# Two conditioned transformer layers with four attention mixers and an MLP

A Trainium2 kernel in Tile, and a series of changes to it. Each change is traced through the code, then its result is given.

`layer_stack` runs `DEPTH` = 2 layers on activations kept transposed as eight [128, 512] tiles in `X["x"]`; each layer is an `attention_layer` with four mixers of four heads, followed by an `mlp_layer`. `Weights` streams the weight blocks through rotating slots and splits them into high and low F32R parts, and TensorE accumulates the partial products in PSUM banks from `psA`, `psT`, `psO` and `psS`. In `softmax`, TensorE writes scores, VectorE adds the bias, negates and takes the row minimum into `nm`, ScalarE takes Exp with row sums in `den`, and `normalise` scales the rows on one of three engines. Each head's product with the values is put off as a `tail` behind the next head's scores. Tile orders conflicting accesses and hands out slots at first writes.

## The inputs

The reference program's inputs, by name, type and shape:

~~~text
x: float32 [1, 512, 1024]
c: float32 [1, 1024]
norm_mix_g: float32 [2, 1024]
norm_mlp_g: float32 [2, 1024]
w_ada: float32 [2, 1024, 6144]
b_ada: float32 [2, 6144]
w_in: float32 [2, 1024, 2284]
w_out: float32 [2, 1024, 1024]
swa_sinks: float32 [2, 4]
mla_q_norm_g: float32 [2, 192]
mla_kv_norm_g: float32 [2, 128]
mla_w_uq: float32 [2, 192, 384]
mla_w_ukv: float32 [2, 128, 512]
nsa_cmp_pos_k: float32 [2, 32, 64]
nsa_cmp_pos_v: float32 [2, 32, 64]
nsa_cmp_k_w1: float32 [2, 2048, 128]
nsa_cmp_k_w2: float32 [2, 128, 64]
nsa_cmp_v_w1: float32 [2, 2048, 128]
nsa_cmp_v_w2: float32 [2, 128, 64]
w_up: float32 [2, 1024, 4096]
w_down: float32 [2, 4096, 1024]
final_norm_g: float32 [1024]
~~~

## The kernel

This version passes the check below. Parts that the changes do not touch are left out, as marked.

~~~python
import math
from contextlib import ExitStack
import numpy as np
import concourse.bass as bass
import concourse.tile as tile
from concourse import mybir
from concourse._compat import with_exitstack
F32 = mybir.dt.float32
F32R = mybir.dt.float32r
AF = mybir.ActivationFunctionType
ALU = mybir.AluOpType
AX = mybir.AxisListType
PSUM = bass.MemoryType.PSUM
P = 128
S = 512
D = 1024
KT = D // P
NADA = 1
AHEAD = (1, 3, 2, 1, 0, 0)
LAHEAD = (2, 3, 2, 1, 0, 0)
PRELOAD = 2
NSPLIT = 3
KPOOL = 5
NJ0 = 1
NSTART = 5
NOUT = (1, 1, 2, 1, 1, 0, 0, 0)
DEPTH = 2
NQ = S // P
NEG = -1e30
TINY = 1e-30
EPS = 1e-6
BIGPOS = 3.0e38
VL = 103
OFF_NMIX, OFF_NMLP, OFF_BADA, OFF_QG, OFF_KVG, OFF_POS, OFF_SINK = 0, 8, 16, 64, 66, 67, 99
OFF_FIN = DEPTH * VL
OFF_C = OFF_FIN + 8
NV = OFF_C + 8
MLA_SCALE = 96 ** -0.5
GELU_K = math.sqrt(2.0 / math.pi)
def wbytes_views(raw, k, n):
    return raw[:, 0 : k * n].rearrange("p (k n) -> p k n", k=k)
class Weights:
# ... lines 43 to 50 left out
    def add(self, ap, k, n, split=True, rows=P):
        self.src.append((ap, k, n, split, rows, self.pool_lo))
    def _load(self):
        i = self.n_load
        ap, k, n, split, rows, _ = self.src[i]
        raw = self.raw_pool.tile([P, 1024], F32, tag="raw", name=f"raw{i}")
# ... lines 57 to 60 left out
    def _split(self):
# ... lines 62 to 66 left out
        if split:
            pool, nb = self.other_pool.get(i, (self.hl_pool, None))
            hi = pool.tile([P, 1024], F32R, tag="whi", name=f"whi{i}", bufs=nb)
            lo = pool.tile([P, 1024], F32R, tag="wlo", name=f"wlo{i}", bufs=nb)
# ... lines 71 to 82 left out
    def get(self):
        i = self.n_get
        self.n_get += 1
        while self.n_load < min(len(self.src), i + 1 + self.load_ahead):
            self._load()
        while self.n_split < min(len(self.src), i + 1 + self.split_ahead):
            self._split()
        return self.parts.pop(i)
@with_exitstack
def layer_stack(ctx: ExitStack, tc: tile.TileContext, a, out):
    nc = tc.nc
    cons = ctx.enter_context(tc.tile_pool(name="cons", bufs=1))
    rawp = ctx.enter_context(tc.tile_pool(name="rawp", bufs=4))
    hlp = ctx.enter_context(tc.tile_pool(name="hlp", bufs=4))
    hsp = ctx.enter_context(tc.tile_pool(name="hsp", bufs=16))
    smp = ctx.enter_context(tc.tile_pool(name="smp", bufs=2))
    wkp = ctx.enter_context(tc.tile_pool(name="wkp", bufs=2))
    xp = ctx.enter_context(tc.tile_pool(name="xp", bufs=1))
    psA = ctx.enter_context(tc.tile_pool(name="psA", bufs=3, space=PSUM))
    psT = ctx.enter_context(tc.tile_pool(name="psT", bufs=2, space=PSUM))
    psO = ctx.enter_context(tc.tile_pool(name="psO", bufs=1, space=PSUM))
    psS = None
    def mmbank(name):
        return psA.tile([P, 512], F32, tag="mm", name=name)
    def tmp_tile(name):
        return wkp.tile([P, S], F32, tag="tmp", name=name, bufs=4)
    vecs = cons.tile([P, NV], F32, name="vecs")
    nc.sync.dma_start(vecs, a["vecs"])
    X = {}
    dram = ctx.enter_context(tc.tile_pool(name="dram", bufs=1, space=bass.MemoryType.DRAM))
    xsave = dram.tile([P, KT, S], F32, name="xsave")
    ident = cons.tile([P, P], F32, name="ident")
    ones = cons.tile([P, 1], F32, name="ones")
    nc.gpsimd.memset(ones, 1.0)
    ones64 = cons.tile([P, 1], F32, name="ones64")
    nc.gpsimd.memset(ones64, 0.0)
    nc.gpsimd.memset(ones64[0:64], 1.0)
    mhalf = cons.tile([P, 8], F32, name="mhalf")
    nc.gpsimd.memset(mhalf, -0.5)
    cs = cons.tile([P, S], F32, name="cs")
    maskL = cons.tile([P, S], F32, name="maskL")
    cbias = cons.tile([P, 16, 32], F32, name="cbias")
    cmask = cons.tile([P, 4, 4], F32, name="cmask")
    bmask = cons.tile([P, 4], F32, name="bmask")
    csum = cons.tile([P, 32], F32, name="csum")
    nc.sync.dma_start(ident, a["ident"])
    def load_consts():
        nc.sync.dma_start(cs, a["cs"])
        nc.sync.dma_start(maskL, a["maskL"])
        nc.sync.dma_start(cbias, a["cbias"])
        nc.sync.dma_start(cmask, a["cmask"])
        nc.sync.dma_start(bmask, a["bmask"])
        nc.sync.dma_start(csum, a["csum"])
    def load_x(src, queue):
        v = xp.tile([P, KT // 2, S], F32, tag="V", name="x")
        tiles = [v[:, k, :] for k in range(KT // 2)]
        for k in (0, 2):
            queue.dma_start(v[:, k : k + 2, :], src[:, k : k + 2, :])
        for k in range(KT // 2, KT):
            tiles.append(xp.tile([P, S], F32, tag="KL", name="x", bufs=4))
            queue.dma_start(tiles[k], src[:, k, :])
        X["x"] = tiles
    cact = cons.tile([P, KT], F32, name="cact")
    cv = vecs[:, OFF_C : OFF_C + KT]
    ce = smp.tile([P, KT], F32, name="ce")
    nc.scalar.activation(ce, cv, AF.Exp, scale=-1.0)
    nc.vector.tensor_scalar_add(ce, ce, 1.0)
    nc.vector.reciprocal(ce, ce)
    nc.vector.tensor_tensor(cact, cv, ce, op=ALU.mult)
    cb = cons.tile([P, D], F32, name="cb")
    mod = [cons.tile([P, 6, KT], F32, name=f"mod{l}") for l in range(DEPTH)]
    W = Weights(nc, rawp, hlp, 3, 3)
    def ada_cols(w, l, part, m, cv=cb):
        off = l * VL + OFF_BADA + 8 * part + m
        last["ada"] = nc.vector.tensor_tensor_reduce(
            out=w, in0=cv, in1=w, scale=1.0, scalar=vecs[:, off : off + 1],
            op0=ALU.mult, op1=ALU.add, accum_out=mod[l][:, part, m : m + 1],
        )
    def ada_start(pool, m, cv):
        raw = pool.tile([P, 2, 1024], F32, tag="ada0", name="ada0", bufs=4)
        for part in (1, 0):
            nc.sync.dma_start(raw[:, part, :], a["wadaP"][m, :, part, :])
            ada_cols(raw[:, part, :], 0, part, m, cv)
# ... lines 166 to 169 left out
    def ada_step(n=1, after=None):
        for _ in range(n):
# ... lines 172 to 174 left out
            if ada_state["pool"] is None:
                raw = rawp.tile([P, 1024], F32, tag="raw", name="adaw")
            else:
                raw = ada_state["pool"].tile([P, 1024], F32, tag="adaw", name="adaw", bufs=2)
# ... lines 179 to 186 left out
    HALVES = ((0, H2), (H2, S))
    ENDS = ((0, H2), (H2, H2 + P), (H2 + P, S))
    class Sums:
        def __init__(self):
            self.acc = wkp.tile([P, S], F32, tag="sqacc", name="sqacc", bufs=1)
            self.begun = False
        def add(self, k, c=slice(0, S)):
# ... lines 194 to 196 left out
            else:
                sq = psT.tile([P, S], F32, tag="pt", name="sq")
                nc.scalar.activation(sq[:, c], X["x"][k][:, c], AF.Square)
                nc.vector.tensor_tensor(self.acc[:, c], self.acc[:, c], sq[:, c], op=ALU.add)
    def rstd_cols(ps, n, scale_cols):
        v = smp.tile([P, 8], F32, tag="rsv", name="rsv")
        for c0, c1, sc in scale_cols:
            nc.vector.tensor_scalar(
                v[:, c0:c1], ps[:, c0:c1], sc, EPS, op0=ALU.mult, op1=ALU.add
            )
        r = smp.tile([P, 8], F32, tag="rs", name="rs")
        last["pow"] = nc.gpsimd.tensor_tensor(r[:, 0:n], v[:, 0:n], mhalf[:, 0:n], op=ALU.pow)
        return r
    def bcast_cols(ps, r, c0, n):
        for j in range(n):
            nc.tensor.matmul(
                ps[:, j * P : (j + 1) * P],
                r[:, c0 + j : c0 + j + 1].to_broadcast([P, P]), ident,
                start=True, stop=True,
            )
    def sbank(name):
        return psS.tile([P, 512], F32, tag="sc", name=name)
    class Rows:
        def __init__(self, sums, parts):
            self.sums, self.parts, self.got = sums, parts, {}
        def cols(self, i):
            return slice(*self.parts[i])
        def sum(self, i):
            t0, t1 = self.parts[i]
            ps = sbank("rsb")
            n = (t1 - t0) // P
            for j in range(n):
                js = slice(t0 + j * P, t0 + (j + 1) * P)
                nc.tensor.matmul(
                    ps[:, 256 + j : 257 + j], self.sums.acc[:, js], ones, start=True, stop=True
                )
            self.got[i] = ps, rstd_cols(ps[:, 256 : 256 + n], n, [(0, n, 1.0 / D)]), n
        def row(self, i):
            ps, r, n = self.got.pop(i)
            bcast_cols(ps, r, 0, n)
            return ps[:, 0 : n * P]
    def norm_cols(l, goff, psc):
        gs = smp.tile([P, KT], F32, tag="gs", name="gs")
# ... lines 240 to 244 left out
    def norm_tile(hh, k, c, rsb, gk, shk):
        t = psT.tile([P, 512], F32, tag="pt", name="ht")[:, 0 : c.stop - c.start]
# ... lines 247 to 252 left out
    def h_tiles(pool, tag, bufs):
        return [
            tuple(pool.tile([P, S], F32R, tag=tag, name=f"h{x}", bufs=bufs) for x in ("hi", "lo"))
            for _ in range(KT)
        ]
    class Norm(Rows):
        def __init__(self, sums, l, goff, psh, psc, pool, tag, bufs):
            super().__init__(sums, HALVES)
            self.l, self.psh = l, psh
            self.mk = lambda: h_tiles(pool, tag, bufs)
            self.gs = lambda: norm_cols(l, goff, psc)
            self.hh = None
        def tiles(self, i):
            rsb = self.row(i)
            if self.hh is None:
                self.hh = self.mk()
                self.gcols = self.gs()
            for k in range(KT):
                norm_tile(
                    self.hh, k, self.cols(i), rsb, self.gcols[:, k : k + 1],
                    mod[self.l][:, self.psh, k : k + 1],
                )
    class Final(Rows):
        def __init__(self, sums):
            super().__init__(sums, ENDS)
        def tiles(self, i):
            rsb = self.row(i)
            c = self.cols(i)
            w = c.stop - c.start
            n = S // w
            for k0 in range(0, KT, n):
                y = tmp_tile("y").rearrange("p (k t) -> p k t", k=n)
                for k in range(k0, k0 + n):
                    nc.vector.scalar_tensor_tensor(
                        y[:, k - k0, :], X["x"][k][:, c], vecs[:, OFF_FIN + k : OFF_FIN + k + 1],
                        rsb, op0=ALU.mult, op1=ALU.mult,
                    )
                nc.sync.dma_start(out[:, k0 : k0 + n, c], y)
    def mm3(ps, w, h, k, first, last, c=slice(0, S)):
        wh, wl = w
        hh, hl = h
        nc.tensor.matmul(ps, wh[:, k, :], hh[:, c], start=first, stop=False)
        nc.tensor.matmul(ps, wh[:, k, :], hl[:, c], start=False, stop=False)
        nc.tensor.matmul(ps, wl[:, k, :], hh[:, c], start=False, stop=last)
    HEAD = 3
    def proj_head(norm, evacs, step=None):
# ... lines 299 to 302 left out
        for i in range(2):
            for k in range(KT):
                for g in range(len(evacs)):
                    mm3(pss[g][:, norm.cols(i)], ws[g], hs[k], k, k == 0, k == KT - 1, norm.cols(i))
                if i == 0 and k == 1:
                    norm.sum(1)
                if i == 0 and k == 5:
                    norm.tiles(1)
        for g, f in enumerate(evacs):
            f(pss[g])
            if step is not None:
                step()
        proj_T(hs, rest, step, sbank)
    def proj_T(hs, evacs, step=None, bank=mmbank):
        for f in evacs:
# ... lines 318 to 322 left out
            f(ps)
            if step is not None:
                step()
    def proj_x(ks, l, part, norm, save=False):
        def update(ps, m, c):
            last["dve"] = nc.vector.scalar_tensor_tensor(
                X["x"][m][:, c], ps, mod[l][:, part, m : m + 1], X["x"][m][:, c], op0=ALU.mult, op1=ALU.add
            )
            if save and c.stop == S:
                nc.sync.dma_start(xsave[:, m, :], X["x"][m])
        n_full = KT if norm is None else KT - HEAD
        for m in range(n_full):
            w = W.get()
            ps = sbank("px") if part == 2 and m == 3 else mmbank("px")
            for i, k in enumerate(ks):
                mm3(ps, w, ks[k], k, i == 0, i == KT - 1)
            update(ps, m, slice(0, S))
            if norm is not None:
                norm.sums.add(m)
            if l == 0:
# ... lines 343 to 347 left out
        for i in range(n):
            c = norm.cols(i)
            for g in range(HEAD):
# ... lines 351 to 358 left out
                if i and g == 1:
                    norm.tiles(i - 1)
    def split(hi, lo, src, scale=None):
        nc.scalar.activation(hi, src, AF.Copy)
        last["dve"] = nc.vector.tensor_tensor(lo, src, hi.bitcast(F32), op=ALU.subtract)
    def attention_layer(l, n1, finish):
# ... lines 365 to 387 left out
        with ExitStack() as es:
            mp = es.enter_context(tc.tile_pool(name=f"mp{l}", bufs=1))
            if l == 0:
                with tc.tile_pool(name="start", bufs=1) as pool:
# ... lines 392 to 394 left out
            qp = es.enter_context(tc.tile_pool(name=f"qp{l}", bufs=1))
            sp = es.enter_context(tc.tile_pool(name=f"sp{l}", bufs=2))
            o_tiles = [None] * 8
            def otile(i):
                if o_tiles[i] is None:
                    o_tiles[i] = mp.tile([P, S], F32, tag="o", name=f"o{i}", bufs=4)
                return o_tiles[i]
            def cw1_tile(g):
                t = qp.tile([P, 8, P], F32, tag="bias", name="cw1", bufs=2)
                nc.sync.dma_start(t, a["cw1"][l, 0, :, 8 * g : 8 * g + 8, :])
                return t
            def bias_tile(name, h0, n=2, w=512):
                t = qp.tile([P, n, w], F32, tag="bias", name=name, bufs=2)
                nc.sync.dma_start(t, a[name][:, h0 : h0 + n, :])
                return t
            def q_evac(dst, i):
                def f(ps):
                    for h in range(2):
                        q = qp.tile([P, S], F32R, tag="Q", name="q", bufs=6)
                        r, o = slice(64 * h, 64 * h + 64), slice(64 - 64 * h, 128 - 64 * h)
                        nc.scalar.activation(q[r], ps[r], AF.Copy, scale=0.125)
                        nc.vector.scalar_tensor_tensor(
                            q[o], ps[r], 0.125, q[r].bitcast(F32), op0=ALU.mult, op1=ALU.subtract
                        )
                        dst[2 * i + h] = q
                return f
            def k_evac(dst, i):
                def f(ps):
                    for h in range(2):
                        kh = qp.tile([P, S], F32R, tag="KH", name="kh", bufs=6)
                        r, o = slice(64 * h, 64 * h + 64), slice(64 - 64 * h, 128 - 64 * h)
                        nc.scalar.activation(kh[r], ps[r], AF.Copy)
                        nc.scalar.activation(kh[o], ps[r], AF.Copy)
                        if i == 0:
                            kl = xp.tile([P, S], F32R, tag="KL", name="kl", bufs=4)
                        else:
                            kl = mp.tile([P, S], F32R, tag="m", name="kl", bufs=8)
                        nc.vector.tensor_tensor(kl[r], ps[r], kh[r].bitcast(F32), op=ALU.subtract)
                        nc.gpsimd.tensor_copy(kl[o], kl[r].bitcast(F32))
                        dst[2 * i + h] = (kh, kl)
                return f
            def v_evac(v, j, ps, nh):
                src = ps[:, 0 : 64 * nh].rearrange("p (h d) -> p h d", h=nh)
                nc.scalar.activation(v[:, j, :, 0, :], src, AF.Copy)
                nc.vector.tensor_tensor(
                    v[:, j, :, 1, :], src, v[:, j, :, 0, :].bitcast(F32), op=ALU.subtract
                )
            def proj_N(ncols, step, evac, js_=range(NQ), ws=None, bank=mmbank):
                if ws is None:
                    ws = [W.get() for _ in range(-(-KT // step))]
                for j in js_:
                    ps = bank("pn")
                    o = ps[:, 0:ncols]
                    for k in range(KT):
                        wh, wl = ws[k // step]
                        hh, hl = hs[k]
                        js = slice(j * P, (j + 1) * P)
                        kk = k % step
                        nc.tensor.matmul(o, hh[:, js], wh[:, kk, :], start=(k == 0), stop=False)
                        nc.tensor.matmul(o, hh[:, js], wl[:, kk, :], start=False, stop=False)
                        nc.tensor.matmul(o, hl[:, js], wh[:, kk, :], start=False, stop=(k == KT - 1))
                    evac(j, ps)
                return ws
            pending = []
            def flush():
                for f in pending:
                    f()
                pending.clear()
            def normalise(e, r, n, gate=None):
                if n == 0 or n >= 3 - l:
                    eng = nc.vector if n else nc.gpsimd
                    if gate is None:
                        eng.tensor_scalar_mul(e, e, r)
                    else:
                        eng.tensor_scalar(e, e, r, gate, op0=ALU.mult, op1=ALU.mult)
                    return
                if gate is not None:
                    nc.vector.tensor_tensor(r, r, gate, op=ALU.mult)
                nc.scalar.activation(e, e, AF.Copy, scale=r)
            def softmax(scores, widths, biases, scale, init, post):
                nm = smp.tile([P, 4], F32, tag="nm", name="nm", bufs=4)
                den = smp.tile([P, 4], F32, tag="den", name="den", bufs=4)
                rc = smp.tile([P, 4], F32, tag="rc", name="rc", bufs=4)
                es_ = []
                for n in range(NQ):
                    w = widths[n]
                    ps = psS.tile([P, 512], F32, tag="sc", name="sc")
                    scores(n, ps[:, 0:w])
                    sink = post is not None and post[0] == "sink"
                    ee = sp.tile([P, w + sink], F32, tag=f"e{n}", name=f"e{n}")
                    e = ee[:, 0:w]
                    if sink:
                        nc.gpsimd.tensor_copy(ee[:, w : w + 1], post[1])
                    nc.vector.tensor_tensor_reduce(
                        out=e, in0=ps[:, 0:w], in1=biases[n],
                        scale=(scale if isinstance(scale, float) else scale[:, n : n + 1]),
                        scalar=init, op0=ALU.add, op1=ALU.min, accum_out=nm[:, n : n + 1],
                    )
                    nc.scalar.activation(
                        ee, ee, AF.Exp, bias=nm[:, n : n + 1], scale=-1.0, accum_out=den[:, n : n + 1]
                    )
                    es_.append(e)
                    if post is None:
                        nc.vector.reciprocal(rc[:, n : n + 1], den[:, n : n + 1])
                        normalise(e, rc[:, n : n + 1], n)
                    elif post[0] == "gate":
                        nc.vector.reciprocal(rc[:, n : n + 1], den[:, n : n + 1])
                        normalise(e, rc[:, n : n + 1], n, post[1](n))
                    else:
                        nc.vector.reciprocal(rc[:, n : n + 1], den[:, n : n + 1])
                        normalise(e, rc[:, n : n + 1], n)
                return es_
            def pv(po, vsrc, p, banks, first, last):
                prods = []
                for bi, bank in enumerate(banks):
                    pt = psT.tile([P, 512], F32, tag="pt", name="pt")
                    c = 0
                    spans = []
                    for j, qs in bank:
# ... lines 514 to 519 left out
                        spans.append((j, qs[0][0], c0, c))
                    wide = 256 if c <= 256 else 512
                    ph = sp.tile([P, wide], F32R, tag=f"ph{wide}", name=f"ph{bi}")[:, 0:c]
                    pl = sp.tile([P, wide], F32R, tag=f"pl{wide}", name=f"pl{bi}")[:, 0:c]
# ... lines 524 to 526 left out
                for i, (j, q0, ph, pl) in enumerate(prods):
                    w = ph.shape[1]
                    end = last and i == len(prods) - 1
                    dst, vhl = po[:, q0 : q0 + w], vsrc(j)
                    nc.tensor.matmul(dst, vhl, ph, start=(first and i == 0), stop=False)
                    nc.tensor.matmul(dst, vhl, pl, start=False, stop=end)
            def o_evac(po, mixer, h):
                ot = otile(2 * mixer + h // 2)
# ... lines 535 to 544 left out
            def rel(t):
                return [t[:, 384 - P * n : 512] for n in range(NQ)]
            osplit = [None] * 8
            def o_done(i):
                hi = hsp.tile([P, S], F32R, tag="hs", name=f"ohi{i}")
                lo = hsp.tile([P, S], F32R, tag="hs", name=f"olo{i}")
                split(hi, lo, o_tiles[i])
                osplit[i] = (hi, lo)
            cw1 = [cw1_tile(g) for g in range(2)]
            csq, kvq, ckvg = [], [], []
            cq = [
                (
                    mp.tile([P, S], F32R, tag="m", name=f"cqh{i}", bufs=8),
                    mp.tile([P, S], F32R, tag="m", name=f"cql{i}", bufs=8),
# ... lines 559 to 561 left out
            def cq_evac(i, rows):
                def f(ps):
                    g = vecs[0:rows, vb + OFF_QG + i : vb + OFF_QG + i + 1]
                    hi, lo = cq[i]
                    csq.append(mp.tile([P, S], F32, tag="o", name="csq", bufs=4))
                    nc.scalar.activation(csq[i], ps, AF.Square)
                    nc.scalar.activation(hi[0:rows], ps[0:rows], AF.Copy, scale=g)
                    nc.vector.scalar_tensor_tensor(
                        lo[0:rows], ps[0:rows], g, hi[0:rows].bitcast(F32),
                        op0=ALU.mult, op1=ALU.subtract,
                    )
                    if i == 1:
                        kr, krb = tmp_tile("kr"), tmp_tile("krb")
                        nc.vector.tensor_tensor(kr[64:96], ps[64:96], cs[64:96], op=ALU.mult)
                        nc.vector.tensor_tensor(krb[64:96], ps[96:128], cs[96:128], op=ALU.mult)
                        nc.vector.tensor_tensor(kr[64:96], kr[64:96], krb[64:96], op=ALU.add)
                        split(hi[64:96], lo[64:96], kr[64:96])
                        for t in (hi, lo):
                            nc.sync.dma_start(t[96:128].bitcast(F32), t[64:96].bitcast(F32))
                return f
            def ckv_evac(ps):
                g = vecs[:, vb + OFF_KVG : vb + OFF_KVG + 1]
                kvq.append(mp.tile([P, S], F32, tag="o", name="kvq", bufs=4))
                ckvg.append(mp.tile([P, S], F32, tag="o", name="ckvg", bufs=4))
                nc.scalar.activation(kvq[0], ps, AF.Square)
                nc.scalar.activation(ckvg[0], ps, AF.Copy, scale=g)
            nq, nk = {}, {}
            cB = []
            def kcvc_evac(ps):
                for kv in range(2):
                    cB.append(mp.tile([P, 16, 32], F32, tag="m", name="cB", bufs=8))
                    po_ = vb + OFF_POS + 16 * kv
                    nc.gpsimd.tensor_copy(cB[kv][:, :, 31:32], vecs[:, po_ : po_ + 16].unsqueeze(2))
                for kv in range(2):
                    r = slice(64 * kv, 64 * kv + 64)
                    v = ps[r].rearrange("p (c i par) -> p par i c", i=8, par=2)
                    for half in range(2):
                        for par in range(2):
                            dst = cB[kv][64 * par : 64 * par + 64, 8 * half : 8 * half + 8, 0:31]
                            src = v[:, par, :, half : half + 31]
                            if half:
                                nc.vector.tensor_copy(dst, src)
                            else:
                                nc.scalar.activation(dst, src, AF.Copy)
            evacs = [
                ckv_evac, cq_evac(0, 128), cq_evac(1, 64), k_evac(nk, 0),
                kcvc_evac, q_evac(nq, 0),
            ]
            if l == 0:
                for f, ps in zip(evacs[:3], pss):
                    f(ps)
            else:
                proj_head(n1, evacs[:4])
            VA = qp.tile([P, NQ, 4, 2, 64], F32R, tag="VA", name="VA")
            gates = qp.tile([P, NQ, 12], F32, tag="gates", name="gates")
            def va_evac(j, ps):
                v_evac(VA, j, ps, 4)
                nc.scalar.activation(gates[:, j, :], ps[:, 256:268], AF.Exp, scale=-1.0)
            def obank(name):
                return psO.tile([P, 512], F32, tag="po", name=name)
            early = range(NJ0) if l == 0 else range(0)
            wsA = proj_N(268, 3, va_evac, early, None, obank) if l == 0 else None
            mps = sbank("mlas")
            for j in range(NQ):
                js = slice(j * P, (j + 1) * P)
                nc.tensor.matmul(mps[:, j : j + 1], csq[0][:, js], ones, start=True, stop=False)
# ... lines 628 to 631 left out
            mr = rstd_cols(mps, 8, [(0, 4, 1.0 / 192), (4, 8, 1.0 / 128)])
            qsc = qp.tile([P, 4], F32, tag="qsc", name="qsc")
            nc.vector.tensor_scalar_mul(qsc, mr[:, 0:4], -MLA_SCALE)
            nxt = range(len(early), len(early) + 1)
            wsA = proj_N(268, 3, va_evac, nxt, wsA)
            rkb = sbank("rkb")
            bcast_cols(rkb, mr, 4, NQ)
            ckh = mp.tile([P, S], F32R, tag="m", name="ckh", bufs=8)
            ckl = mp.tile([P, S], F32R, tag="m", name="ckl", bufs=8)
            nc.vector.tensor_tensor(ckvg[0], ckvg[0], rkb, op=ALU.mult)
            split(ckh, ckl, ckvg[0])
            krh, krl = cq[1]
            proj_N(268, 3, va_evac, range(len(early) + 1, NQ), wsA)
            wq, wkv = W.get(), W.get()
            if l == 0:
                for f, ps in zip(evacs[3:], pss[3:]):
                    f(ps)
            VM = xp.tile([P, NQ, 4, 2, 64], F32R, tag="V", name="VM")
            def mla_v(j0):
                ps = psT.tile([P, 512], F32, tag="pt", name="mv")
                for j in (j0, j0 + 1):
# ... lines 653 to 656 left out
                    nc.tensor.matmul(o, ckl[:, js], wkv[0][:, 0, 256:512], start=False, stop=True)
                src = ps.rearrange("p (j h d) -> p j h d", j=2, h=4)
                v = VM[:, j0 : j0 + 2]
                nc.scalar.activation(v[:, :, :, 0, :], src, AF.Copy)
                nc.vector.tensor_tensor(
                    v[:, :, :, 1, :], src, v[:, :, :, 0, :].bitcast(F32), op=ALU.subtract
                )
            mlaq, mlak = {}, {}
            def mla_k(pair):
# ... lines 666 to 670 left out
                for hh in range(2):
                    h = 2 * pair + hh
                    kh = qp.tile([P, S], F32R, tag="KH", name="mkh", bufs=6)
                    kl = xp.tile([P, S], F32R, tag="KL", name="mkl", bufs=4)
# ... lines 675 to 680 left out
            def mla_q(h):
# ... lines 682 to 689 left out
                qh = qp.tile([P, S], F32R, tag="Q", name="mqh", bufs=6)
                ql = qp.tile([P, S], F32R, tag="Q", name="mql", bufs=6)
                split(qh, ql, ps)
                mlaq[h] = (qh, ql)
            def mla_head(h):
                (qh, ql), (kh, kl) = mlaq[h], mlak[h]
                def scores(n, ps):
                    w = P * (n + 1)
                    qs = slice(n * P, n * P + P)
                    nc.tensor.matmul(ps, qh[:, qs], kh[:, 0:w], start=True, stop=False)
                    nc.tensor.matmul(ps, qh[:, qs], kl[:, 0:w], start=False, stop=False)
                    nc.tensor.matmul(ps, ql[:, qs], kh[:, 0:w], start=False, stop=True)
                p = softmax(scores, causal_w, rel(maskL), qsc, BIGPOS, None)
                flush()
                def tail():
                    po = psO.tile([P, 512], F32, tag="po", name="po")
                    pv(po, lambda j: VM[:, j, h, :, :], p, causal_banks, True, True)
                    o_evac(po, 1, h)
                    if h % 2:
                        o_done(2 + h // 2)
# ... lines 710 to 725 left out
            cw2 = qp.tile([P, 192], F32, tag="cw2", name="cw2")
            nc.sync.dma_start(cw2, a["cw2"][l])
            hps = mmbank("cmph")
            def compress(kv):
                for g in range(4):
                    for j in range(4):
# ... lines 732 to 751 left out
            hx = qp.tile([P, 2, 31], F32, tag="hx", name="hx")
            hu = qp.tile([P, 2, 31], F32, tag="hu", name="hu")
# ... lines 754 to 761 left out
            grep = qp.tile([P, 4, 32], F32, tag="grep", name="grep")
# ... lines 763 to 770 left out
            for part in range(2):
                t = mp.tile([P, S], F32R, tag="m", name="kc", bufs=8)
                nc.gpsimd.memset(t.bitcast(F32), 0.0)
                kcs.append(t)
            for c0, n in ((0, 3), (480, 1)):
# ... lines 776 to 780 left out
                )
                split(hi, lo, src)
            vcf = tmp_tile("vcf")[:, 0:256].rearrange("p (h d) -> p h d", h=4)
            nc.vector.tensor_tensor(
                vcf, cps[:, 64:128].unsqueeze(1).to_broadcast([P, 4, 64]),
                bmask.unsqueeze(2).to_broadcast([P, 4, 64]), op=ALU.mult,
            )
            vc = mp.tile([P, 4, 2, 64], F32R, tag="m", name="vc", bufs=8)
# ... lines 789 to 792 left out
            cst = psS.tile([P, 512], F32, tag="sc", name="csc")
            for h in range(4):
                for i, t in enumerate(kcs):
                    nc.tensor.matmul(
                        cst, t[:, h * P : (h + 1) * P], nq[h], start=(h == 0 and i == 0),
                        stop=(h == 3 and i == 1),
                    )
            css = tmp_tile("css")
            nc.scalar.activation(css, cst, AF.Copy)
            cps2 = psT.tile([P, 512], F32, tag="pt", name="cps2")
            for n in range(NQ):
                nc.tensor.transpose(
                    cps2[:, n * P : (n + 1) * P], css[:, n * P : (n + 1) * P], ident
                )
            ce_ = tmp_tile("ce_").rearrange("p (a c) -> p a c", c=32)
            cm = smp.tile([P, 16], F32, tag="cm", name="cm")
            nc.vector.tensor_tensor(ce_, cps2.rearrange("p (a c) -> p a c", c=32), cbias, op=ALU.add)
            nc.vector.tensor_reduce(cm, ce_, axis=AX.X, op=ALU.max)
            nc.vector.tensor_tensor(ce_, ce_, cm.unsqueeze(2).to_broadcast([P, 16, 32]), op=ALU.subtract)
            nc.scalar.activation(ce_, ce_, AF.Exp)
            cd = smp.tile([P, 16], F32, tag="cd", name="cd")
            nc.vector.tensor_reduce(cd, ce_, axis=AX.X, op=ALU.add)
            nc.vector.tensor_scalar_max(cd, cd, TINY)
            cd4 = cd.rearrange("p (n h) -> p n h", h=4)
            nc.vector.reciprocal(cd, cd)
            nc.vector.tensor_tensor(cd4, cd4, gates[:, :, 0:4], op=ALU.mult)
            nc.vector.tensor_tensor(cd4, cd4, cmask, op=ALU.mult)
            nc.vector.tensor_tensor(ce_, ce_, cd.unsqueeze(2).to_broadcast([P, 16, 32]), op=ALU.mult)
            mq, mk, sq_, sk = {}, {}, {}, {}
            biasM, biasS = [], []
            fills = []
            def fill():
                if fills:
                    fills.pop(0)()
            def proj_VB():
                VB.append(xp.tile([P, NQ, 4, 2, 64], F32R, tag="V", name="VB"))
                proj_N(256, 4, lambda j, ps: v_evac(VB[0], j, ps, 4))
            VB = []
            for f in (k_evac(mk, 0), k_evac(mk, 1), q_evac(mq, 0), q_evac(mq, 1)):
# ... lines 832 to 836 left out
            for h in range(4):
                pos_ = {}
                for br in range(2):
                    kh, kl = nk[br]
                    def scores(n, ps, kh=kh, kl=kl, h=h):
                        w = P * (n + 1)
                        qs = slice(n * P, n * P + P)
                        nc.tensor.matmul(ps, nq[h][:, qs], kh[:, 0:w], start=True, stop=False)
                        nc.tensor.matmul(ps, nq[h][:, qs], kl[:, 0:w], start=False, stop=True)
                    gcol = 4 * (br + 1) + h
                    p = softmax(
                        scores, causal_w, rel(biasN[h // 2][:, h % 2, :]), -1.0, BIGPOS,
                        ("gate", lambda n, c=gcol: gates[:, n, c : c + 1]),
                    )
                    flush()
                    if h == br == 0:
                        pct = psT.tile([P, 512], F32, tag="pt", name="pct")
# ... lines 854 to 858 left out
                        pch = mp.tile([P, S], F32R, tag="m", name="pch", bufs=8)
                        pcl = mp.tile([P, S], F32R, tag="m", name="pcl", bufs=8)
                        split(pch, pcl, pct)
                    def tail(h=h, br=br, p=p, pos_=pos_):
                        if br == 0:
                            pos_["po"] = psO.tile([P, 512], F32, tag="po", name="po")
                        po = pos_["po"]
                        pv(
                            po, lambda j: VA[:, j, 2 + br, :, :],
                            p, causal_banks, br == 0, False,
                        )
                        if br == 1:
                            nc.tensor.matmul(po, vc[:, h, :, :], pcl, start=False, stop=False)
                            nc.tensor.matmul(po, vc[:, h, :, :], pch, start=False, stop=True)
                            o_evac(po, 2, h)
                            if h % 2:
                                o_done(4 + h // 2)
# ... lines 876 to 880 left out
            for h in range(4):
                kh, kl = mk[h]
                def scores(n, ps, kh=kh, kl=kl, h=h):
                    w = P * (n + 1)
                    qs = slice(n * P, n * P + P)
                    nc.tensor.matmul(ps, mq[h][:, qs], kh[:, 0:w], start=True, stop=False)
                    nc.tensor.matmul(ps, mq[h][:, qs], kl[:, 0:w], start=False, stop=True)
                p = softmax(scores, causal_w, rel(biasM[h // 2][:, h % 2, :]), -1.0, BIGPOS, None)
                flush()
                def tail(h=h, p=p):
                    po = psO.tile([P, 512], F32, tag="po", name="po")
                    pv(po, lambda j: VB[0][:, j, h, :, :], p, causal_banks, True, True)
                    o_evac(po, 3, h)
                    if h % 2:
                        o_done(6 + h // 2)
# ... lines 896 to 900 left out
            nsink = smp.tile([P, 4], F32, tag="nsink", name="nsink")
            sinks = vecs[:, vb + OFF_SINK : vb + OFF_SINK + 4]
            nc.vector.tensor_scalar_mul(nsink, sinks, -1.0)
            swa_banks = [
                [(0, [(0, 0), (1, 0)]), (2, [(2, P), (3, 0)])],
                [(1, [(1, P), (2, 0)]), (3, [(3, P)])],
            ]
            for h in range(4):
# ... lines 909 to 911 left out
                def scores(n, ps, q=q, kh=kh, kl=kl):
                    k0 = P * max(n - 1, 0)
                    k1 = P * (n + 1)
                    qs = slice(n * P, n * P + P)
                    nc.tensor.matmul(ps, q[:, qs], kh[:, k0:k1], start=True, stop=False)
                    nc.tensor.matmul(ps, q[:, qs], kl[:, k0:k1], start=False, stop=True)
                bs = [biasS[0][:, h, 128:256]] + [biasS[0][:, h, :]] * 3
                p = softmax(
                    scores, [P, 256, 256, 256], bs, -1.0, nsink[:, h : h + 1],
                    ("sink", nsink[:, h : h + 1]),
                )
                flush()
                def tail(h=h, p=p, g=g):
                    po = psO.tile([P, 512], F32, tag="po", name="po")
                    pv(po, lambda j: VA[:, j, g, :, :], p, swa_banks, True, True)
                    o_evac(po, 0, h)
                    if h % 2:
                        o_done(h // 2)
# ... lines 930 to 932 left out
            flush()
            while ada_state["i"] < 24 - sum(NOUT) and l == 0:
                ada_step(1)
            finish({k: osplit[k] for k in (2, 3, 4, 5, 6, 7, 0, 1)})
    def mlp_layer(l, ap_, n2, norm):
        if True:
# ... lines 939 to 946 left out
            for kind, c in order:
                for m in range(8):
                    W.add(a["wup"][l, 8 * c + m] if kind == "up" else a["wdown"][l, c, m], KT, P)
            def up_evac(c, m):
                def f(ps):
                    r = ap_.tile([P, S], F32, tag="r", name="r", bufs=2)
                    t = ap_.tile([P, S], F32, tag="t", name="t", bufs=2)
                    if c % 2:
                        hi, lo = (
                            ap_.tile([P, S], F32R, tag="act", name=f"a{x}", bufs=16) for x in range(2)
                        )
                    else:
                        hi, lo = (hsp.tile([P, S], F32R, tag="hs", name=f"a{x}") for x in range(2))
                    nc.scalar.activation(r, ps, AF.Relu)
                    nc.vector.scalar_tensor_tensor(t, ps, 0.0, r, op0=ALU.max, op1=ALU.mult)
                    split(hi, lo, t)
                    acts[c, m] = (hi, lo)
# ... lines 964 to 971 left out
    def start(pool, n):
# ... lines 973 to 977 left out
        psC = cps.enter_context(tc.tile_pool(name="psC", bufs=1, space=PSUM))
        cbP = psC.tile([P, D], F32, name="cbP")
# ... lines 980 to 984 left out
        acc = wkp.tile([P, S], F32, tag="sqacc", name="sqacc", bufs=1)
# ... lines 986 to 990 left out
        rsb = psO.tile([P, 512], F32, tag="po", name="rsb0")
        ps = psT.tile([P, 512], F32, tag="pt", name="nsum")
# ... lines 993 to 1000 left out
        pss += [psT.tile([P, 512], F32, tag="pt", name="pj") for _ in range(min(n, 5) - 3)]
        W.other_pool.update({i: (pool, 4) for i in range(4)})
        ws = []
        gs = smp.tile([P, KT], F32, tag="gs", name="gs")
# ... lines 1005 to 1028 left out
        for _ in range(NADA):
            i = ada_state["i"]
            raw = pool.tile([P, 2, 1024], F32, tag="ada0", name="ada0", bufs=4)
# ... lines 1032 to 1042 left out
        psS = ctx.enter_context(tc.tile_pool(name="psS", bufs=2, space=PSUM))
        def part(g, w, k, h):
            nc.tensor.matmul(
                pss[g], ws[g][w][:, k, :], hs[k][h], start=(k + w + h == 0),
                stop=(k == KT - 1 and w == 1),
            )
# ... lines 1049 to 1061 left out
    for l in range(DEPTH):
        box = {}
        def finish(ks, l=l, box=box):
            box["ks"] = ks
        attention_layer(l, n1, finish)
        with tc.tile_pool(name=f"mlp{l}", bufs=1) as ap_:
# ... lines 1068 to 1073 left out
            if l + 1 < DEPTH:
                n1 = Norm(sums, l + 1, OFF_NMIX, 0, 1, hsp, "hs", 16)
                norm = n1
            else:
                norm = Final(sums)
            mlp_layer(l, ap_, n2, norm)
# ... lines 1080 to 1083 left out
def _shape_constants():
# ... lines 1085 to 1088 left out
    def table(width, slope, lo, hi):
        dist = q - (np.arange(width)[None, :] - (width - P))
        ok = (dist >= lo) & (dist < hi)
        return np.where(ok, -(f(slope) * dist.astype(f)), f(NEG)).astype(f)
    c = {}
    c["ident"] = np.eye(P, dtype=f)
# ... lines 1095 to 1100 left out
    cos, sin = np.cos(ang).astype(f), np.sin(ang).astype(f)
    cs = np.zeros((P, S), f)
    cs[0:64] = 1
    cs[64:80], cs[80:96] = cos, cos
    cs[96:112], cs[112:128] = -sin, sin
    c["cs"] = cs
    cb = np.full((P, 4, 4, 32), NEG, f)
    cmk = np.zeros((P, 4, 4), f)
    for n in range(4):
        dist = (n * P + q) - (np.arange(31)[None, :] * 16 + 31)
        for h in range(4):
            cb[:, n, h, :31] = np.where(dist >= 0, -(nsa[h] * dist.astype(f)), f(NEG))
        cmk[:, n, :] = (dist >= 0).any(1, keepdims=True)
    c["cbias"] = cb.reshape(P, 16, 32)
    c["cmask"] = cmk
    pc = np.arange(P)[:, None] % 32
    c["csum"] = ((pc == np.arange(32)[None, :]) | (pc == 31)).astype(f)
    c["bmask"] = (np.arange(P)[:, None] // 32 == np.arange(4)[None, :]).astype(f)
    return c
def _ktiles(w):
    return w.reshape(-1, P, w.shape[1]).transpose(1, 0, 2)
def _layout(i):
# ... lines 1123 to 1125 left out
    a["xT"] = i["x"][0].T.reshape(KT, P, S).transpose(1, 0, 2)
    v = np.zeros((P, NV), f)
    def cols(t):
        return t.reshape(-1, P).T
# ... lines 1130 to 1161 left out
    def mk(wt):
        L, K, M = wt.shape
        return wt.reshape(L, K // P, P, M // P, P).transpose(0, 3, 2, 1, 4)
# ... lines 1165 to 1177 left out
def kernel(**inputs):
# ... lines 1179 to 1182 left out
    aps = {
        k: nc.dram_tensor(f"in_{k}", t.shape, F32, kind="ExternalInput").ap() for k, t in arrays.items()
    }
    out = nc.dram_tensor("out_t", (P, KT, S), F32, kind="ExternalOutput").ap()
# ... lines 1187 to 1192 left out
~~~

## The check

Each version is built for the chip and then run in the instruction-level simulator with its race detector on. The run must end, and the outputs must be finite and agree with the reference within bounds. A version can fail by a data race (a PSUM bank conflict among them), a semaphore race, a deadlock, NaN or inf, wrong values, a read of memory that it has not written, or a refusal by the build. The simulator fills memory that was never written with NaN and refuses most reads of bytes that still belong to an earlier tile. Tile gives a tile its slot at its first write; tiles of one tag take their slots in the order in which the code first writes them, while other ready work may be reordered; a deadlock over slots is found when the kernel is built.

## Change 1, to the kernel above

~~~diff
--- before.py
+++ after.py
@@ -491,7 +491,7 @@
                         scalar=init, op0=ALU.add, op1=ALU.min, accum_out=nm[:, n : n + 1],
                     )
                     nc.scalar.activation(
-                        ee, ee, AF.Exp, bias=nm[:, n : n + 1], scale=-1.0, accum_out=den[:, n : n + 1]
+                        e, e, AF.Exp, bias=nm[:, n : n + 1], scale=-1.0, accum_out=den[:, n : n + 1]
                     )
                     es_.append(e)
                     if post is None:
@@ -499,8 +499,17 @@
                         normalise(e, rc[:, n : n + 1], n)
                     elif post[0] == "gate":
                         nc.vector.reciprocal(rc[:, n : n + 1], den[:, n : n + 1])
-                        normalise(e, rc[:, n : n + 1], n, post[1](n))
+                        nc.vector.tensor_tensor(
+                            rc[:, n : n + 1], rc[:, n : n + 1], post[1](n), op=ALU.mult
+                        )
+                        normalise(e, rc[:, n : n + 1], n)
                     else:
+                        snk = post[1]
+                        se = smp.tile([P, 1], F32, tag="se", name="se", bufs=4)
+                        nc.scalar.activation(se, nm[:, n : n + 1], AF.Exp, bias=snk)
+                        nc.vector.tensor_tensor(
+                            den[:, n : n + 1], den[:, n : n + 1], se, op=ALU.add
+                        )
                         nc.vector.reciprocal(rc[:, n : n + 1], den[:, n : n + 1])
                         normalise(e, rc[:, n : n + 1], n)
                 return es_
~~~

The sink's share of the softmax denominator moves from an extra column of `ee` to a separate Exp into `se` added to `den`, and the gate is multiplied into `rc` before `normalise`. Two things are to be checked: whether the bias `post[1]` gives `se` the exponent with which the sink belongs in `den`, and whether `rc` holds reciprocal times gate whenever a gated `normalise` reads it.

`tensor_tensor_reduce` writes the negated scores into `e` and takes their minimum together with `init`. With `init` equal to `nsink[:, h : h + 1]`, a row gets `nm` = -m, where m is the larger of the sink and the row's top score. The Exp over `e` has `scale=-1.0` and bias `nm`, so a score s contributes exp(s - m), and the sink owes exp(sink - m), whose exponent never exceeds 0.

The call still passes `("sink", nsink[:, h : h + 1])`, so `nc.scalar.activation(se, nm[:, n : n + 1], AF.Exp, bias=snk)` evaluates exp(-m - sink). With m >= sink this exponent is at most -2 times the sink, and it reaches that where the sink is the larger of the two. With sink -45 and m -44 it is 89, beyond the 88.7 at which fp32 Exp overflows, and `se` becomes infinite where exp(-1) is owed. Smaller magnitudes leave a finite but wrong denominator.

For the gate, `reciprocal` writes the `rc` column, `tensor_tensor` multiplies it by `post[1](n)`, and `normalise` then reads it without a gate. Tile orders these accesses, so that part holds; the sign of the sink does not.

Verdict: it produces NaN or inf.

Result: the version produced NaN or inf.

~~~text
NonfiniteError: dt.float32@nm_2744_set:[[4, 128], [1, 1]]_acted has 1 nonfinite elements, 0.78125%
~~~

## Change 2, to the kernel above

~~~diff
--- before.py
+++ after.py
@@ -122,7 +122,7 @@
     cs = cons.tile([P, S], F32, name="cs")
     maskL = cons.tile([P, S], F32, name="maskL")
     cbias = cons.tile([P, 16, 32], F32, name="cbias")
-    cmask = cons.tile([P, 4, 4], F32, name="cmask")
+    cmask = cons.tile([P, 4, 32], F32, name="cmask")
     bmask = cons.tile([P, 4], F32, name="bmask")
     csum = cons.tile([P, 32], F32, name="csum")
     nc.sync.dma_start(ident, a["ident"])
@@ -480,18 +480,14 @@
                     w = widths[n]
                     ps = psS.tile([P, 512], F32, tag="sc", name="sc")
                     scores(n, ps[:, 0:w])
-                    sink = post is not None and post[0] == "sink"
-                    ee = sp.tile([P, w + sink], F32, tag=f"e{n}", name=f"e{n}")
-                    e = ee[:, 0:w]
-                    if sink:
-                        nc.gpsimd.tensor_copy(ee[:, w : w + 1], post[1])
+                    e = sp.tile([P, w], F32, tag=f"e{n}", name=f"e{n}")
                     nc.vector.tensor_tensor_reduce(
                         out=e, in0=ps[:, 0:w], in1=biases[n],
                         scale=(scale if isinstance(scale, float) else scale[:, n : n + 1]),
                         scalar=init, op0=ALU.add, op1=ALU.min, accum_out=nm[:, n : n + 1],
                     )
                     nc.scalar.activation(
-                        ee, ee, AF.Exp, bias=nm[:, n : n + 1], scale=-1.0, accum_out=den[:, n : n + 1]
+                        e, e, AF.Exp, bias=nm[:, n : n + 1], scale=-1.0, accum_out=den[:, n : n + 1]
                     )
                     es_.append(e)
                     if post is None:
@@ -499,8 +495,17 @@
                         normalise(e, rc[:, n : n + 1], n)
                     elif post[0] == "gate":
                         nc.vector.reciprocal(rc[:, n : n + 1], den[:, n : n + 1])
-                        normalise(e, rc[:, n : n + 1], n, post[1](n))
+                        nc.vector.tensor_tensor(
+                            rc[:, n : n + 1], rc[:, n : n + 1], post[1](n), op=ALU.mult
+                        )
+                        normalise(e, rc[:, n : n + 1], n)
                     else:
+                        snk = post[1]
+                        se = smp.tile([P, 1], F32, tag="se", name="se", bufs=4)
+                        nc.scalar.activation(se, nm[:, n : n + 1], AF.Exp, bias=snk)
+                        nc.vector.tensor_tensor(
+                            den[:, n : n + 1], den[:, n : n + 1], se, op=ALU.add
+                        )
                         nc.vector.reciprocal(rc[:, n : n + 1], den[:, n : n + 1])
                         normalise(e, rc[:, n : n + 1], n)
                 return es_
@@ -597,12 +602,10 @@
                     v = ps[r].rearrange("p (c i par) -> p par i c", i=8, par=2)
                     for half in range(2):
                         for par in range(2):
-                            dst = cB[kv][64 * par : 64 * par + 64, 8 * half : 8 * half + 8, 0:31]
-                            src = v[:, par, :, half : half + 31]
-                            if half:
-                                nc.vector.tensor_copy(dst, src)
-                            else:
-                                nc.scalar.activation(dst, src, AF.Copy)
+                            nc.scalar.activation(
+                                cB[kv][64 * par : 64 * par + 64, 8 * half : 8 * half + 8, 0:31],
+                                v[:, par, :, half : half + 31], AF.Copy,
+                            )
             evacs = [
                 ckv_evac, cq_evac(0, 128), cq_evac(1, 64), k_evac(nk, 0),
                 kcvc_evac, q_evac(nq, 0),
@@ -632,8 +635,6 @@
             mr = rstd_cols(mps, 8, [(0, 4, 1.0 / 192), (4, 8, 1.0 / 128)])
             qsc = qp.tile([P, 4], F32, tag="qsc", name="qsc")
             nc.vector.tensor_scalar_mul(qsc, mr[:, 0:4], -MLA_SCALE)
-            nxt = range(len(early), len(early) + 1)
-            wsA = proj_N(268, 3, va_evac, nxt, wsA)
             rkb = sbank("rkb")
             bcast_cols(rkb, mr, 4, NQ)
             ckh = mp.tile([P, S], F32R, tag="m", name="ckh", bufs=8)
@@ -641,7 +642,7 @@
             nc.vector.tensor_tensor(ckvg[0], ckvg[0], rkb, op=ALU.mult)
             split(ckh, ckl, ckvg[0])
             krh, krl = cq[1]
-            proj_N(268, 3, va_evac, range(len(early) + 1, NQ), wsA)
+            proj_N(268, 3, va_evac, range(len(early), NQ), wsA)
             wq, wkv = W.get(), W.get()
             if l == 0:
                 for f, ps in zip(evacs[3:], pss[3:]):
@@ -810,13 +811,18 @@
             nc.vector.tensor_reduce(cm, ce_, axis=AX.X, op=ALU.max)
             nc.vector.tensor_tensor(ce_, ce_, cm.unsqueeze(2).to_broadcast([P, 16, 32]), op=ALU.subtract)
             nc.scalar.activation(ce_, ce_, AF.Exp)
+            c4 = ce_.rearrange("p (n h) c -> p n h c", h=4)
+            nc.vector.tensor_tensor(
+                c4, c4, cmask.unsqueeze(2).to_broadcast([P, 4, 4, 32]), op=ALU.mult
+            )
             cd = smp.tile([P, 16], F32, tag="cd", name="cd")
             nc.vector.tensor_reduce(cd, ce_, axis=AX.X, op=ALU.add)
             nc.vector.tensor_scalar_max(cd, cd, TINY)
-            cd4 = cd.rearrange("p (n h) -> p n h", h=4)
             nc.vector.reciprocal(cd, cd)
-            nc.vector.tensor_tensor(cd4, cd4, gates[:, :, 0:4], op=ALU.mult)
-            nc.vector.tensor_tensor(cd4, cd4, cmask, op=ALU.mult)
+            nc.vector.tensor_tensor(
+                cd.rearrange("p (n h) -> p n h", h=4), cd.rearrange("p (n h) -> p n h", h=4),
+                gates[:, :, 0:4], op=ALU.mult,
+            )
             nc.vector.tensor_tensor(ce_, ce_, cd.unsqueeze(2).to_broadcast([P, 16, 32]), op=ALU.mult)
             mq, mk, sq_, sk = {}, {}, {}, {}
             biasM, biasS = [], []
@@ -918,7 +924,7 @@
                 bs = [biasS[0][:, h, 128:256]] + [biasS[0][:, h, :]] * 3
                 p = softmax(
                     scores, [P, 256, 256, 256], bs, -1.0, nsink[:, h : h + 1],
-                    ("sink", nsink[:, h : h + 1]),
+                    ("sink", sinks[:, h : h + 1]),
                 )
                 flush()
                 def tail(h=h, p=p, g=g):
@@ -1105,12 +1111,12 @@
     cs[96:112], cs[112:128] = -sin, sin
     c["cs"] = cs
     cb = np.full((P, 4, 4, 32), NEG, f)
-    cmk = np.zeros((P, 4, 4), f)
+    cmk = np.zeros((P, 4, 32), f)
     for n in range(4):
         dist = (n * P + q) - (np.arange(31)[None, :] * 16 + 31)
         for h in range(4):
             cb[:, n, h, :31] = np.where(dist >= 0, -(nsa[h] * dist.astype(f)), f(NEG))
-        cmk[:, n, :] = (dist >= 0).any(1, keepdims=True)
+        cmk[:, n, :31] = dist >= 0
     c["cbias"] = cb.reshape(P, 16, 32)
     c["cmask"] = cmk
     pc = np.arange(P)[:, None] % 32
~~~

Compressed probabilities are masked per column through a wider `cmask`, the sink term is added to `den` through `se`, the copies from `ps` into `cB` are made by ScalarE alone, and one `proj_N` call is folded away. Two things are to be checked: whether `cmask` broadcast over `c4` zeroes exactly the disallowed columns, and whether `sinks` as bias makes `se` match the exponent used for `e`.

`ce_` holds 16 groups of 32 columns, and `c4` reads them as block n, head h, column c. `cmask.unsqueeze(2).to_broadcast([P, 4, 4, 32])` repeats one [4, 32] mask over the heads. `cmk[:, n, :31] = dist >= 0` uses the `dist` that decides `cbias`, and column 31 stays 0, so exactly the disallowed columns are zeroed. For n = 0 and q below 31 no column is allowed: all entries become 0, `cd` becomes `TINY`, its reciprocal 1e30 stays finite, and the final product is 0.

The call passes `sinks[:, h : h + 1]` while `init` remains `nsink`. Thus `nm` = -m with m at least the sink, `e` is exp(s - m), and `se` is exp(sink - m) with an exponent of at most 0. Tile orders both ScalarE writes before the VectorE addition into `den`.

The folded `proj_N` covers blocks 1 to 3 in layer 0 and 0 to 3 in layer 1, and no printed line between the old and new call takes a weight or first writes a tile of a tag that `proj_N` writes: `rkb` takes `sc`, and `ckh` and `ckl` take `m`. The ScalarE copies into `cB` keep their slices.

Verdict: it passes the check.

Result: the version passed the check.

## Change 3, on top of change 2

~~~diff
--- before.py
+++ after.py
@@ -306,7 +306,7 @@
                     mm3(pss[g][:, norm.cols(i)], ws[g], hs[k], k, k == 0, k == KT - 1, norm.cols(i))
                 if i == 0 and k == 1:
                     norm.sum(1)
-                if i == 0 and k == 5:
+                if i == 0 and k == 4:
                     norm.tiles(1)
         for g, f in enumerate(evacs):
             f(pss[g])
@@ -460,17 +460,13 @@
                 for f in pending:
                     f()
                 pending.clear()
-            def normalise(e, r, n, gate=None):
-                if n == 0 or n >= 3 - l:
-                    eng = nc.vector if n else nc.gpsimd
-                    if gate is None:
-                        eng.tensor_scalar_mul(e, e, r)
-                    else:
-                        eng.tensor_scalar(e, e, r, gate, op0=ALU.mult, op1=ALU.mult)
-                    return
-                if gate is not None:
-                    nc.vector.tensor_tensor(r, r, gate, op=ALU.mult)
-                nc.scalar.activation(e, e, AF.Copy, scale=r)
+            def normalise(e, r, n):
+                if n == 0:
+                    nc.gpsimd.tensor_scalar_mul(e, e, r)
+                elif n >= 3 - l:
+                    nc.vector.tensor_scalar_mul(e, e, r)
+                else:
+                    nc.scalar.activation(e, e, AF.Copy, scale=r)
             def softmax(scores, widths, biases, scale, init, post):
                 nm = smp.tile([P, 4], F32, tag="nm", name="nm", bufs=4)
                 den = smp.tile([P, 4], F32, tag="den", name="den", bufs=4)
~~~

In `proj_head`, `norm.tiles(1)` is issued one k-step earlier, and `normalise` loses its gate argument while keeping its choice of engine by `n`. Two things are to be checked: whether the bank and slots that `norm.tiles(1)` needs can be had at that point without a cycle of waits, and whether every gated call of `normalise` receives an `rc` already multiplied by its gate.

`norm.sum(1)` runs at k = 1 and stores its `psS` bank in `got[1]`, so `row(1)` finds it at k = 4. Between the old and the new position stand only the `mm3` calls of k = 5, which write `pss` banks already first written at k = 0. No first write of any tag is crossed, so slots are handed out in the same order. The `bcast_cols` matmuls wait for `r`, which comes from the sum matmuls, a VectorE `tensor_scalar` and the GpSimd `pow`; none of these waits for the k = 5 matmuls, so there is no circle. The Trainium skill's page "PSUM — Partial Sum Buffer" says that a starting matmul clears written-bits only in its own bank, so the open groups in `pss` keep theirs.

In the version it starts from, the gate branch of `softmax` multiplies `rc[:, n : n + 1]` by `post[1](n)` and then calls `normalise(e, rc[:, n : n + 1], n)`. The other two branches also pass three arguments. Each of the three engine choices therefore scales `e` once by the finished column.

Verdict: it passes the check.

Result: the version passed the check.
